# Two-layer encoder with attention, Hyena and Fourier mixing, and product-key experts

A Trainium2 kernel in raw Bass, and a series of changes to it. Each change is traced through the code, then its result is given.

Each of two layers normalises `x`, mixes tokens by attention, a Hyena long convolution and a Fourier branch, and then adds a product-key expert block whose tables `tab_u` and `tab_v` are streamed from DRAM. The sync engine loads 296 weight tiles per layer into the four slots of `raw`. ScalarE copies each half tile to `tab_hi`, GpSimd or VectorE subtracts to form `tab_lo`, and TensorE multiplies with both parts and raises `half_used`. Expert gates are built as matmuls of two one-hot matrices in `onehot`, and VectorE multiplies them into `work`, which `w_hi` and `w_lo` then split for the V product. Order between engines comes from explicit semaphores, and the waits built with `at` count from `layer * signal.per_layer`.

## The inputs

The reference program's inputs, by name, type and shape:

~~~text
x: float32 [1, 256, 1024]
norm1_g: float32 [2, 1024]
w_in: float32 [2, 1024, 1792]
q_norm_g: float32 [2, 64]
k_norm_g: float32 [2, 64]
hy_conv_w: float32 [2, 3, 768]
hy_conv_b: float32 [2, 768]
hy_w1: float32 [2, 17, 64]
hy_b1: float32 [2, 64]
hy_freq1: float32 [2, 64]
hy_w2: float32 [2, 64, 64]
hy_b2: float32 [2, 64]
hy_freq2: float32 [2, 64]
hy_w3: float32 [2, 64, 1024]
hy_bias: float32 [2, 2, 256]
fn_w: float32 [2, 4, 64, 64]
fn_b: float32 [2, 256]
mix_norm_g: float32 [2, 1024]
w_out: float32 [2, 1024, 1024]
norm2_g: float32 [2, 1024]
peer_w_query: float32 [2, 1024, 2048]
peer_sub_keys: float32 [2, 2, 8, 128, 128]
peer_u: float32 [2, 16384, 1024]
peer_v: float32 [2, 16384, 1024]
final_g: float32 [1024]
~~~

## The kernel

This version passes the check below. Parts that the changes do not touch are left out, as marked.

~~~python
from contextlib import ExitStack
import concourse.bass as bass
from concourse import mybir
ALU = mybir.AluOpType
ACT = mybir.ActivationFunctionType
AX = mybir.AxisListType
F32 = mybir.dt.float32
F32R = mybir.dt.float32r
U32 = mybir.dt.uint32
P = 128
DEPTH = 2
SEQ = 256
D = 1024
TB = SEQ // P
DT = D // P
HEAD = 64
HEADS, KV_HEADS = 8, 2
A_W, KV_W, HY_W, FN_W = 512, 128, 256, 256
QKV = A_W + 2 * KV_W
CT = (3 * HY_W + FN_W) // P
IN_COLS = QKV + CT * P
PH, KEYS, TOPK = 8, 128, 16
HP = 2 * PH
PICKS = PH * TOPK
EPS = 1e-6
NEG = -3.0e38
INV_2PI = 0.15915494309189535
ROUND = 12582912.0
TWO_PI = (6.28125, 0.0019350051879882812, 3.019916050561733e-07)
SIN_MAX = 3.1415925
PV = {"g1": 0, "g2": 8, "gm": 16, "cw": 24, "cb": 42, "hb": 48, "fb": 52, "b1": 54, "f1": 55, "b2": 56, "f2": 57}
PV_N = 58
PM = {"w1": 0, "w2": 64, "w3": 128, "fw": 1152}
PM_N = 1408
KC = {"ident": 0, "iota": 128, "ones": 256, "cos": 384, "sin": 512, "neg_half": 640, "not_first": 641, "iota16": 642}
KC_N = 658
CF = {"z": 0, "decay": 256, "sin0": 768, "cosn": 1280, "bc": 1536, "bs": 1664}
CF_N = 1792
CD = {"cos": 0, "sin": 512, "icos": 1024, "isin": 1536, "fc": 2048, "fs": 2560}
CD_N = 3072
FILTER_C, FILTER_M = 0, 1792
DFT, GAIN_QK = 3200, 6272
LOADED_AHEAD = 6912
SINE, FILT, FILT_SQ, F_SUM, F_DIF, F_RN = 6912, 7936, 9984, 12032, 13056, 14080
PROBS, PROBS_T, MIXED_SQ = 6912, 9984, 0
TAPS = 9984
SPEC = 14592
ROPE_TAB = 17152
XN = 19712
P_QKV, P_T, FN_U = 21760, 23296, 24844
CONV, Z_T, ROPE, QN = 25356, 26892, 27404, 28684
Q_T, K_T, FN_P = 29964, 30988, 31500
QUERY_T = 0
SUBKEYS = SPEC
CAND, EQ, SCORES = 24576, 26624, 28672
GUARD = 96
A0, B0, O0, Q0, U0, V0, TILES = 0, 8, 16, 24, 40, 168, 296
OUT_ORDER = (6, 7, 4, 5, 0, 1, 2, 3)
EARLY = 40
LO_POOL = 2 * (O0 + 8) + 2 * EARLY
LO_DVE = 2 * TILES - LO_POOL
DVE_STEPS = 51
class Signal:
    def __init__(self, sem, per_layer):
        self.sem, self.per_layer = sem, per_layer
def at(signal, layer, count):
    return signal.sem, layer * signal.per_layer + count
def hybrid_encoder(nc, x_in, w_proj, sub_keys, tab_u, tab_v, pvec, pmat, gain_qk, kconst, cfilter,
                   cdft, final_g, out):
    with ExitStack() as ctx:
        def sb(name, shape, dt=F32):
            return ctx.enter_context(nc.sbuf_tensor(name, shape, dt))
        def sig(name, per_layer):
            return Signal(ctx.enter_context(nc.semaphore(name)), per_layer)
# ... lines 75 to 89 left out
        ps = ctx.enter_context(nc.psum_tensor("ps", [P, 8, 512], F32))
# ... lines 91 to 94 left out
        def area(start, n):
            return workf[:, start:start + n]
# ... lines 97 to 103 left out
        def par(name, i=0, rows=P):
            return pv[0:rows, PV[name] + i:PV[name] + i + 1]
# ... lines 106 to 134 left out
        def mat(name):
            return dft[:, CD[name]:CD[name] + 512].rearrange("p (b f) -> p b f", b=TB)
# ... lines 137 to 164 left out
        eq = area(EQ, PICKS * TOPK).rearrange("p (n r) -> p n r", r=TOPK)
        v_top = onef[:, 0:512].rearrange("p (b k n) -> p b k n", b=TB, k=HP)
        i_top = onef[:, 512:1024].bitcast(U32).rearrange("p (b k n) -> p b k n", b=TB, k=HP)
        i_topf = onef[:, 1024:1536].rearrange("p (b k n) -> p b k n", b=TB, k=HP)
        best = onef[:, 1536:1792].rearrange("p (b h n) -> p b h n", b=TB, h=PH)
        pos = onef[:, 1792:2048].bitcast(U32).rearrange("p (b n) -> p b n", b=TB)
        place_u = onef[:, 0:256].bitcast(U32).rearrange("p (s n) -> p s n", s=2)
        place_f = onef[:, 256:512].rearrange("p (s n) -> p s n", s=2)
        const_in = sig("const_in", 0)
        x_landed = sig("x_landed", 0)
        params_in = sig("params_in", 64)
        dft_in = sig("dft_in", 16)
        gqk_in = sig("gqk_in", 16)
# ... lines 178 to 245 left out
        scores_act = sig("scores_act", 4)
        scores_dve = sig("scores_dve", 4)
        best_done = sig("best_done", 1)
        gate_exp = sig("gate_exp", 1)
        topk_done = sig("topk_done", 1)
        picksT_ready = sig("picksT_ready", 1)
        picksT_done = sig("picksT_done", 1)
        gelu_done = sig("gelu_done", 64)
        hot_i = sig("hot_i", 64)
        hot_j = sig("hot_j", 64)
        hot_pool = sig("hot_pool", 64)
        gates_ready = sig("gates_ready", 64)
        weighted = sig("weighted", 64)
        whi_done = sig("whi_done", 128)
        wlo_done = sig("wlo_done", 128)
        layer_done = sig("layer_done", 1)
        fin = sig("fin", 0)
# ... lines 263 to 265 left out
        def settled(eng):
            eng.drain()
        def half(buf, n, h, width=512):
            return buf[:, n % buf.shape[1], h * width:(h + 1) * width]
        def lo_count(n, h):
            if n < Q0:
                return lo_pool, 2 * n + h + 1
            return lo_dve, 2 * (n - Q0) + h + 1
        LO_U = 2 * (U0 - Q0 - EARLY)
        LO_V = 2 * (V0 - Q0 - EARLY)
        LO_E = 2 * Q0
        @block.sync
        def _(sp):
            def load_params(layer):
                sp.dma_start(pv[:, :], pvec[layer, :, :]).then_inc(params_in.sem, 16)
                sp.dma_start(fc, cfilter[:, :]).then_inc(params_in.sem, 16)
                sp.dma_start(fm[:, 0:704], pmat[layer, :, 0:704]).then_inc(params_in.sem, 16)
                sp.dma_start(fm[:, 704:1408], pmat[layer, :, 704:1408]).then_inc(params_in.sem, 16)
                sp.dma_start(dft, cdft[:, :]).then_inc(dft_in.sem, 16)
                sp.dma_start(gqk, gain_qk[layer, :, :]).then_inc(gqk_in.sem, 16)
            def load_channels(layer, k):
                sp.dma_start(raw[:, k % 4, :], w_proj[layer, k * P:(k + 1) * P, 0:D])\
                  .then_inc(raw_in[k % 4].sem, 16)
            sp.dma_start(x[:, :, :], x_in.rearrange("(b p) d -> p b d", p=P)).then_inc(x_landed.sem, 16)
            sp.dma_start(kc[:, :], kconst[:, :]).then_inc(const_in.sem, 16)
            load_params(0)
            for k in range(4):
                load_channels(0, k)
            with sp.Fori(0, DEPTH) as l:
                following = (l + 1) % DEPTH
                def slot_free(n):
                    signal, count = lo_count(n - 4, 1)
                    sp.wait_ge(*at(signal, l, count))
                for k in range(4, DT):
                    slot_free(A0 + k)
                    load_channels(l, k)
                for k in range(DT):
                    slot_free(B0 + k)
                    sp.dma_start(raw[:, k % 4, 0:QKV], w_proj[l, k * P:(k + 1) * P, D:D + QKV]).then_inc(raw_in[k % 4].sem, 16)
                for n, c in enumerate(OUT_ORDER):
                    slot_free(O0 + n)
                    sp.dma_start(raw[:, n % 4, :], w_proj[l, c * P:(c + 1) * P, IN_COLS:IN_COLS + D]).then_inc(raw_in[n % 4].sem, 16)
                for n in range(16):
                    slot_free(Q0 + n)
                    if n == 4:
                        sp.wait_ge(*at(hyena_done, l, 2))
                        sp.dma_start(subk, sub_keys[l, :, :]).then_inc(subk_in.sem, 16)
                    k, c = n // 2, n % 2
                    sp.dma_start(raw[:, n % 4, :], w_proj[l, k * P:(k + 1) * P, IN_COLS + (c + 1) * D:IN_COLS + (c + 2) * D])\
                      .then_inc(raw_in[n % 4].sem, 16)
                for n in range(4):
                    slot_free(U0 + n)
                    sp.dma_start(raw[:, n, :], tab_u[l, n, :, :]).then_inc(raw_in[n].sem, 16)
                def stream(i, table, signal, offset):
                    for s in range(4):
                        j = i * 4 + s
                        sp.wait_ge(*at(signal, l, j * 2 + offset - 6))
                        sp.dma_start(raw[:, s, :], table[l, j, :, :]).then_inc(raw_in[s].sem, 16)
                with sp.Fori(1, EARLY // 4 + 1) as i:
                    stream(i, tab_u, lo_pool, LO_E)
                with sp.Fori(EARLY // 4 + 1, 32) as i:
                    stream(i, tab_u, lo_dve, LO_U)
                with sp.Fori(0, 12) as i:
                    stream(i, tab_v, lo_dve, LO_V)
                sp.wait_ge(*at(whi_done, l, LOADED_AHEAD // SEQ + 1))
                sp.wait_ge(*at(wlo_done, l, LOADED_AHEAD // SEQ + 1))
                load_params(following)
                with sp.Fori(12, 32) as i:
                    stream(i, tab_v, lo_dve, LO_V)
                for k in range(4):
                    sp.wait_ge(*at(lo_dve, l, LO_DVE + 2 * (k - 3)))
                    load_channels(following, k)
            sp.wait_ge(layer_done.sem, DEPTH + 1)
            sp.dma_start(area(8192, D), final_g[:, :]).then_inc(fg_in.sem, 16)
            sp.wait_ge(fin.sem, 1)
            sp.dma_start(out.rearrange("(b p) d -> p b d", p=P), xn).then_inc(out_written.sem, 16)
            sp.wait_ge(out_written.sem, 16)
            sp.wait_ge(params_in.sem, (DEPTH + 1) * 64)
            sp.wait_ge(dft_in.sem, (DEPTH + 1) * 16)
            sp.wait_ge(gqk_in.sem, (DEPTH + 1) * 16)
            for s in range(4):
                sp.wait_ge(raw_in[s].sem, DEPTH * raw_in[s].per_layer + 16)
        @block.tensor
        def _(pe):
            mm, tr = nc.tensor.matmul, nc.tensor.transpose
            pe.wait_ge(const_in.sem, 16)
            with pe.Fori(0, DEPTH) as l:
                def in_halves(n, h):
                    pe.wait_ge(*at(hi_done, l, 2 * n + h + 1))
                    signal, count = lo_count(n, h)
                    pe.wait_ge(*at(signal, l, count))
                pe.wait_ge(layer_done.sem, l + 1)
                pe.wait_ge(*at(params_in, l, 64))
                mm(ps[0:64, 0, 0:256], fm[0:17, PM["w1"]:PM["w1"] + 64], fc[0:17, CF["z"]:CF["z"] + 256],
                   start=True, stop=True).then_inc(mlp_ready.sem, 1)
                def transpose_x(done):
                    pe.wait_ge(*at(xn_done, l, done))
                    for k in range(DT):
                        for b in range(TB):
                            last = tr(ps[:, 4 + k // 2, (k % 2) * 256 + b * P:(k % 2) * 256 + (b + 1) * P],
                                      xn[:, b, k * P:(k + 1) * P], ident)
                        if k % 2:
                            last.then_inc(xT_ready.sem, 1)
                def channels(k):
                    for h in range(2):
                        in_halves(A0 + k, h)
                        for c in range(4 * h, 4 * h + 4):
# ... lines 373 to 378 left out
                            last = mm(bank, lo, x_hi[:, k, :], start=False, stop=(k == DT - 1), skip_group_check=True)
                        last.then_inc(half_used.sem, 1)
                transpose_x(2)
                pe.wait_ge(*at(h_hi, l, 8))
# ... lines 383 to 386 left out
                mm(ps[:, 4, 0:256], fm[0:64, PM["w2"]:PM["w2"] + P], f_h1,
                   start=True, stop=True).then_inc(mlp_ready.sem, 1)
                channels(1)
                channels(2)
# ... lines 391 to 404 left out
                pe.wait_ge(*at(sumdif_done, l, 1))
                pe.wait_ge(*at(dft_in, l, 16))
                for n, (m, c, src, bank) in enumerate((
                        (mat("cos"), 0, f_sum, 4), (mat("cos"), P, f_sum, 5), (sin0, 0, f_dif, 7),
# ... lines 409 to 454 left out
                def hyena_inverse(o):
                    pe.wait_ge(*at(y_spec_done, l, o + 1))
                    for c in range(2):
                        for n, name in enumerate(("icos", "isin")):
                            for f in range(2):
                                last = mm(ps[:, 0, c * 256:(c + 1) * 256], y_spec[:, n, f, c * P:(c + 1) * P],
                                          mat(name)[:, f, :], start=(n + f == 0), stop=(n + f == 2))
                    last.then_inc(y_ready.sem, 1)
# ... lines 463 to 500 left out
                def attention_transposes(u):
                    pe.wait_ge(*at(probs_done, l, u + 1))
                    for kb in range(TB):
                        for s in range(4):
                            last = tr(ps[:, 4 + 2 * (u % 2) + kb, s * P:(s + 1) * P],
                                      probs[:, u % 2, s, kb * P:(kb + 1) * P], ident)
                    last.then_inc(pT_ready.sem, 1)
# ... lines 508 to 549 left out
                for n, c in enumerate(OUT_ORDER):
# ... lines 551 to 555 left out
                    for h in range(2):
                        in_halves(O0 + n, h)
                        hi, lo = half(tab_hi, O0 + n, h), half(tab_lo, O0 + n, h)
                        for b in range(TB):
# ... lines 560 to 563 left out
                            last = mm(bank, x_lo[:, c, tok], hi, start=False, stop=final)
                        last.then_inc(half_used.sem, 1)
                transpose_x(4)
                pe.wait_ge(*at(h_hi, l, 16))
                pe.wait_ge(*at(h_lo, l, 16))
                for n in range(16):
                    k, part = n // 2, n % 2
                    for h in range(2):
                        in_halves(Q0 + n, h)
                        for c in range(4):
# ... lines 574 to 580 left out
                            last = mm(bank, lo, x_hi[:, k, :], start=False, stop=(k == DT - 1), skip_group_check=True)
                        last.then_inc(half_used.sem, 1)
                pe.wait_ge(*at(subk_in, l, 16))
                pe.wait_ge(*at(query_act, l, 4))
# ... lines 585 to 591 left out
                pe.wait_ge(*at(scores_dve, l, 2))
                def u_product(i, first, signal, offset):
                    for s in range(4):
                        j = i * 4 + s
# ... lines 596 to 598 left out
                        for h in range(2):
                            pe.wait_ge(*at(hi_done, l, j * 2 + 2 * U0 + h + 1))
                            pe.wait_ge(*at(signal, l, j * 2 + offset + h + 1))
                            for k in range(4):
                                col = slice(k * P, (k + 1) * P)
# ... lines 604 to 606 left out
                                last = mm(bank, lo, x_hi[:, 4 * h + k, :], start=False, stop=(h + k == 4))
                            last.then_inc(half_used.sem, 1)
                u_product(0, True, lo_pool, LO_E)
                with pe.Fori(1, EARLY // 4) as i:
# ... lines 611 to 616 left out
                        last = tr(ps[:, 4 + n // 2, (n % 2) * 256 + b * P:(n % 2) * 256 + (b + 1) * P],
                                  chosen[:, n, b, :], ident)
                last.then_inc(picksT_ready.sem, 1)
                def gates(i, first):
                    for s in range(2):
                        n = i * 2 + s
                        pe.wait_ge(*at(hot_pool, l, n + 1))
                        pe.wait_ge(*at(hot_j, l, n + 1))
                        if not first:
                            pe.wait_ge(*at(weighted, l, n - 1))
                        for t in range(4):
                            last = mm(ps[:, 2 + s, t * P:(t + 1) * P], onehot[:, s, 0, t, :], onehot[:, s, 1, t, :],
                                      start=True, stop=True)
                        last.then_inc(gates_ready.sem, 1)
                gates(0, True)
                with pe.Fori(1, 32) as i:
                    gates(i, False)
                pe.wait_ge(*at(picksT_done, l, 1))
                def v_product(i, first, final):
                    for s in range(4):
                        j = i * 4 + s
                        pe.wait_ge(*at(whi_done, l, j + 1))
                        pe.wait_ge(*at(wlo_done, l, j + 1))
                        for h in range(2):
                            pe.wait_ge(*at(hi_done, l, j * 2 + 2 * V0 + h + 1))
                            pe.wait_ge(*at(lo_dve, l, j * 2 + LO_V + h + 1))
                            hi, lo = half(tab_hi, s, h), half(tab_lo, s, h)
                            for b in range(TB):
                                tok = slice(b * P, (b + 1) * P)
                                bank = ps[:, 4 + 2 * b + h, :]
                                mm(bank, w_hi[:, s % 2, tok], lo, start=(first and s == 0), stop=False,
                                   skip_group_check=True)
                                mm(bank, w_hi[:, s % 2, tok], hi, start=False, stop=False, skip_group_check=True)
                                last = mm(bank, w_lo[:, s % 2, tok], hi, start=False, stop=(final and s == 3),
                                          skip_group_check=True)
                            last.then_inc(half_used.sem, 1)
                v_product(0, True, False)
                with pe.Fori(1, 31) as i:
# ... lines 655 to 657 left out
        def _(act):
            fn = nc.scalar.activation
            act.wait_ge(x_landed.sem, 16)
            with act.Fori(0, DEPTH) as l:
                def upper(n, h, width=512):
                    if n >= 2:
                        act.wait_ge(*at(half_used, l, 2 * n + h - 3))
                    if h == 0:
                        act.wait_ge(*at(raw_in[n % 4], l, 16 * (n // 4 + 1)))
                    fn(half(tab_hi, n, h, width), half(raw, n, h, width), ACT.Copy).then_inc(hi_done.sem, 1)
                def square_sums():
                    for b in range(TB):
                        fn(x_lo[:, b * 4:(b + 1) * 4, :], x[:, b, :].rearrange("p (k t) -> p k t", k=4), ACT.Square,
                           accum_out=ss[:, b:b + 1]).then_inc(sq_sum.sem, 1)
                def transposed_upper(gain, ready):
                    for k in range(DT):
                        if k % 2 == 0:
                            act.wait_ge(*at(xT_ready, l, ready + k // 2 + 1))
                        fn(x_hi[:, k, :], ps[:, 4 + k // 2, (k % 2) * 256:(k % 2) * 256 + 256], ACT.Copy,
                           scale=par(gain, k)).then_inc(h_hi.sem, 1)
                act.wait_ge(layer_done.sem, l + 1)
                square_sums()
# ... lines 680 to 682 left out
                upper(1, 1)
                act.wait_ge(*at(params_in, l, 64))
                transposed_upper("g1", 0)
                act.wait_ge(*at(sine_arg, l, 1))
# ... lines 687 to 700 left out
                act.wait_ge(*at(f_norm_ready, l, 1))
                fn(f_rn, ps[:, 6, :], ACT.Sqrt, bias=EPS).then_inc(f_root_done.sem, 1)
                upper(7, 0)
                upper(7, 1)
# ... lines 705 to 728 left out
                def z_transposed(o):
                    act.wait_ge(*at(zT_ready, l, o + 1))
                    fn(z_t, ps[:, 0, :].rearrange("p (b c) -> p b c", b=TB), ACT.Copy).then_inc(zT_done.sem, 1)
# ... lines 732 to 740 left out
                def probs_transposed(u):
                    act.wait_ge(*at(pT_ready, l, u + 1))
                    fn(probs_t[:, u, 0, :, :], ps[:, 4 + 2 * (u % 2), :].rearrange("p (s q) -> p s q", q=P),
                       ACT.Copy).then_inc(pT_act.sem, 1)
                def attention_out(b):
                    act.wait_ge(*at(attn_ready, l, 2 * b + 2))
                    fn(mixed_sq[:, 0:4, b * P:(b + 1) * P], ps[:, 3, :].rearrange("p (k q) -> p k q", k=4),
                       ACT.Square).then_inc(attn_sq.sem, 1)
                    for k in range(4):
                        last = fn(x_hi[:, k, b * P:(b + 1) * P], ps[:, 3, k * P:(k + 1) * P], ACT.Copy,
                                  scale=par("gm", k))
                    last.then_inc(mix_hi.sem, 1)
# ... lines 753 to 792 left out
                upper(Q0, 1)
                act.wait_ge(*at(half_used, l, 2 * Q0))
                for b in range(TB):
                    act.wait_ge(*at(out_added, l, 4 + b + 1))
# ... lines 797 to 805 left out
                upper(U0, 1)
                act.wait_ge(*at(half_used, l, 2 * U0))
                for g in range(4):
                    fn(query_t[:, 2 * g:2 * g + 2, :], ps[:, g, :].rearrange("p (k t) -> p k t", k=2),
                       ACT.Copy).then_inc(query_act.sem, 1)
                upper(U0 + 1, 0)
                upper(U0 + 1, 1)
                for g in range(4):
                    act.wait_ge(*at(scores_ready, l, 4 + g + 1))
                    fn(scores[:, 1, 4 * g:4 * g + 4, :], ps[:, 4 + g, :].rearrange("p (k n) -> p k n", k=4),
                       ACT.Copy).then_inc(scores_act.sem, 1)
                def u_upper(i, s):
                    for h in range(2):
                        act.wait_ge(*at(half_used, l, i * 8 + 2 * (U0 + s) + h - 3))
                        if h == 0:
                            act.wait_ge(*at(raw_in[s], l, i * 16 + 16 * (U0 // 4 + 1)))
                        fn(half(tab_hi, s, h), half(raw, s, h), ACT.Copy).then_inc(hi_done.sem, 1)
                def gelu(n, bank):
                    act.wait_ge(*at(half_used, l, n * 4 + 2 * U0 + 4))
                    fn(work[:, bass.ds(2 * n, 2), :], ps[:, bank, :].rearrange("p (k t) -> p k t", k=2),
                       ACT.Gelu).then_inc(gelu_done.sem, 1)
                def u_quad(i):
                    u_upper(i, 0)
                    u_upper(i, 1)
                    gelu(i * 2 - 1, 1)
                    u_upper(i, 2)
                    u_upper(i, 3)
                    gelu(i * 2, 0)
                u_upper(0, 2)
                u_upper(0, 3)
                gelu(0, 0)
                with act.Fori(1, 8) as i:
                    u_quad(i)
                act.wait_ge(*at(best_done, l, 1))
                fn(best.rearrange("p b h n -> p (b h n)"), best.rearrange("p b h n -> p (b h n)"),
                   ACT.Exp).then_inc(gate_exp.sem, 1)
                with act.Fori(8, GUARD // 4) as i:
                    u_quad(i)
                act.wait_ge(*at(topk_done, l, 1))
                with act.Fori(GUARD // 4, 32) as i:
                    u_quad(i)
                gelu(63, 1)
                def v_quad(i):
                    for s in range(4):
                        for h in range(2):
                            act.wait_ge(*at(half_used, l, i * 8 + 2 * (V0 + s) + h - 3))
                            if h == 0:
                                act.wait_ge(*at(raw_in[s], l, i * 16 + 16 * (V0 // 4 + 1)))
                            else:
                                fn(w_hi[:, s % 2, :], work[:, i * 4 + s, :], ACT.Copy).then_inc(whi_done.sem, 1)
                            fn(half(tab_hi, s, h), half(raw, s, h), ACT.Copy).then_inc(hi_done.sem, 1)
                act.wait_ge(*at(weighted, l, 64))
                with act.Fori(0, 32) as i:
                    v_quad(i)
            act.wait_ge(layer_done.sem, DEPTH + 1)
            for b in range(TB):
                fn(x_lo[:, b * 4:(b + 1) * 4, :], x[:, b, :].rearrange("p (k t) -> p k t", k=4), ACT.Square,
                   accum_out=ss[:, b:b + 1]).then_inc(sq_sum.sem, 1)
        @block.gpsimd
        def _(pool):
            tt = nc.gpsimd.tensor_tensor
            pool.wait_ge(const_in.sem, 16)
            with pool.Fori(0, DEPTH) as l:
                def inverse_root(n, dst, src, width):
                    pool.wait_ge(*at(mean_sq, l, n))
                    tt(dst, src, neg_half.broadcast_to([P, width]), ALU.pow).then_inc(inv_root.sem, 1)
                def lower(n, h, width=512):
                    if n >= 2:
                        pool.wait_ge(*at(half_used, l, 2 * n + h - 3))
                    pool.wait_ge(*at(hi_done, l, 2 * n + h + 1))
                    tt(half(tab_lo, n, h, width), half(raw, n, h, width), half(tab_hi, n, h, width).bitcast(F32),
                       ALU.subtract).then_inc(lo_pool.sem, 1)
                pool.wait_ge(layer_done.sem, l + 1)
                inverse_root(1, rinv, ms, 2)
                for n in range(A0, B0):
                    lower(n, 0)
                    lower(n, 1)
                pool.wait_ge(*at(gqk_in, l, 16))
                g5 = gqk.rearrange("p (h a e d) -> p h a e d", h=10, a=2, e=2)
                for b in range(TB):
# ... lines 886 to 893 left out
                for n in range(B0, O0):
                    lower(n, 0, 384)
                    lower(n, 1, 384)
                pool.wait_ge(*at(conv_taps, l, 1))
                tt(conv, conv, tap1, ALU.add).then_inc(pool_step.sem, 1)
                pool.wait_ge(*at(pool_step, l, 1))
                tt(conv, conv, tap2, ALU.add).then_inc(conv_done.sem, 1)
                inverse_root(2, r20, ms20, 20)
                pool.wait_ge(*at(qn_done, l, 1))
                pool.wait_ge(*at(rope_tab_done, l, 1))
                rot5 = rot.rearrange("p (b h a e d) -> p b h a e d", b=TB, h=10, a=2, e=2)
                qn5 = qn.rearrange("p (b h a e d) -> p b h a e d", b=TB, h=10, a=2, e=2)
# ... lines 906 to 918 left out
                def u_lower(i):
                    for s in range(4):
                        for h in range(2):
                            pool.wait_ge(*at(half_used, l, i * 8 + 2 * (U0 + s) + h - 3))
                            pool.wait_ge(*at(hi_done, l, i * 8 + 2 * (U0 + s) + h + 1))
                            tt(half(tab_lo, s, h), half(raw, s, h), half(tab_hi, s, h).bitcast(F32),
                               ALU.subtract).then_inc(lo_pool.sem, 1)
                with pool.Fori(0, EARLY // 4) as i:
                    u_lower(i)
                def scale_hot(i):
                    for s in range(2):
                        n = i * 2 + s
                        pool.wait_ge(*at(hot_i, l, n + 1))
                        tt(onehot[:, s, 0, :, :], onehot[:, s, 0, :, :],
                           picks[:, 2, bass.ds(n * 4, 4)].rearrange("p (t a) -> p t a", a=1).broadcast_to([P, 4, P]),
                           ALU.mult).then_inc(hot_pool.sem, 1)
                with pool.Fori(0, 32) as i:
                    scale_hot(i)
            pool.wait_ge(mean_sq.sem, DEPTH * 4 + 1)
            tt(rinv, ms, neg_half.broadcast_to([P, 2]), ALU.pow).then_inc(inv_root.sem, 1)
        @block.vector
        def _(dve):
            v = nc.vector
            dve.wait_ge(x_landed.sem, 16)
            v.memset(small[:, 127:128], 0.0).then_inc(layer_done.sem, 1)
            dve.wait_ge(const_in.sem, 16)
            with dve.Fori(0, DEPTH) as l:
                count = [0]
                def link(ins):
                    count[0] += 1
                    ins.then_inc(dve_step.sem, 1)
                    dve.wait_ge(*at(dve_step, l, count[0]))
                def norm_scale(n):
                    dve.wait_ge(*at(sq_sum, l, 2 * n + 2))
                    v.tensor_scalar(ms, ss, 1.0 / D, EPS, ALU.mult, ALU.add).then_inc(mean_sq.sem, 1)
                    dve.wait_ge(*at(inv_root, l, (1, 4)[n]))
                    for b in range(TB):
                        v.tensor_scalar(xn[:, b, :], x[:, b, :], rinv[:, b:b + 1], None, ALU.mult)\
                            .then_inc(xn_done.sem, 1)
                def transposed_lower(gain, done):
                    for k in range(DT):
                        if k % 2 == 0:
                            dve.wait_ge(*at(h_hi, l, done + k + 2))
                        v.scalar_tensor_tensor(x_lo[:, k, :], ps[:, 4 + k // 2, (k % 2) * 256:(k % 2) * 256 + 256],
                                               par(gain, k), x_hi[:, k, :].bitcast(F32), ALU.mult, ALU.subtract)\
                            .then_inc(h_lo.sem, 1)
# ... lines 965 to 973 left out
                norm_scale(0)
                dve.wait_ge(*at(params_in, l, 64))
                sine_argument(0, 0)
                transposed_lower("g1", 0)
# ... lines 978 to 1003 left out
                v.tensor_copy(fn_m.rearrange("p m q c -> p (m q c)"), ps[:, 5, :]).then_inc(fn_m_done.sem, 1)
                dve.wait_ge(*at(half_used, l, 2 * (B0 + DT)))
                for n in range(4):
                    v.tensor_copy(p_qkv[:, n // 2, (n % 2) * 384:(n % 2) * 384 + 384], ps[:, 4 + n, 0:384])\
# ... lines 1008 to 1060 left out
                def softmax_scale(u):
                    g = u % 2
                    dve.wait_ge(*at(exp_done, l, u + 1))
                    link(v.reciprocal(rrs[:, 4 * g:4 * g + 4], rs[:, 4 * g:4 * g + 4]))
                    v.tensor_tensor(probs[:, g, :, :], probs[:, g, :, :],
                                    rrs[:, 4 * g:4 * g + 4].rearrange("p (s a) -> p s a", a=1)
                                    .broadcast_to([P, 4, 256]), ALU.mult).then_inc(probs_done.sem, 1)
                def probs_transposed(u):
                    dve.wait_ge(*at(pT_ready, l, u + 1))
                    v.tensor_copy(probs_t[:, u, 1, :, :],
                                  ps[:, 5 + 2 * (u % 2), :].rearrange("p (s q) -> p s q", q=P))\
                        .then_inc(pT_dve.sem, 1)
                def mixed_lower(n, parts):
                    dve.wait_ge(*at(mix_hi, l, n))
                    for k, tok, src in parts:
                        last = v.scalar_tensor_tensor(x_lo[:, k, tok], src, par("gm", k),
                                                      x_hi[:, k, tok].bitcast(F32), ALU.mult, ALU.subtract)
                    last.then_inc(mix_lo.sem, 1)
                def attention_lower(n, b):
                    mixed_lower(n, [(k, slice(b * P, (b + 1) * P), ps[:, 3, k * P:(k + 1) * P]) for k in range(4)])
# ... lines 1081 to 1115 left out
                def lower(n, h):
                    dve.wait_ge(*at(half_used, l, 2 * n + h - 3))
                    dve.wait_ge(*at(hi_done, l, 2 * n + h + 1))
                    v.tensor_tensor(half(tab_lo, n, h), half(raw, n, h), half(tab_hi, n, h).bitcast(F32),
                                    ALU.subtract).then_inc(lo_dve.sem, 1)
                for n in range(Q0, U0):
                    lower(n, 0)
                    lower(n, 1)
                dve.wait_ge(*at(half_used, l, 2 * U0))
                for g in range(4):
                    v.tensor_copy(query_t[:, 8 + 2 * g:10 + 2 * g, :],
# ... lines 1127 to 1157 left out
                v.tensor_tensor(bests, bests, ssg.rearrange("p (n a) -> p n a", a=1).broadcast_to([P, 16, 16]),
                                ALU.subtract).then_inc(best_done.sem, 1)
                for b in range(TB):
                    link(v.tensor_single_scalar(place_u[:, 0, :], pos[:, b, :], 4, op=ALU.logical_shift_right))
# ... lines 1162 to 1177 left out
                def u_lower(i):
                    for s in range(4):
                        for h in range(2):
                            dve.wait_ge(*at(half_used, l, i * 8 + 2 * (U0 + s) + h - 3))
                            dve.wait_ge(*at(hi_done, l, i * 8 + 2 * (U0 + s) + h + 1))
                            v.tensor_tensor(half(tab_lo, s, h), half(raw, s, h), half(tab_hi, s, h).bitcast(F32),
                                            ALU.subtract).then_inc(lo_dve.sem, 1)
                settled(dve)
                with dve.Fori(EARLY // 4, 32) as i:
                    u_lower(i)
                dve.wait_ge(*at(picksT_ready, l, 1))
                link(v.tensor_copy(picks[:, 0:2, :], ps[:, 4, :].rearrange("p (n t) -> p n t", n=2)))
                v.tensor_copy(picks[:, 2, :], ps[:, 5, 0:256]).then_inc(picksT_done.sem, 1)
                dve.wait_ge(*at(picksT_done, l, 1))
                dve.wait_ge(*at(gelu_done, l, 64))
                def hot(i, s, side, signal, early):
                    n = i * 2 + s
                    if not early:
                        dve.wait_ge(*at(gates_ready, l, n - 1))
                    v.tensor_tensor(onehot[:, s, side, :, :],
                                    iota.rearrange("p (a c) -> p a c", a=1).broadcast_to([P, 4, P]),
                                    picks[:, side, bass.ds(n * 4, 4)].rearrange("p (t a) -> p t a", a=1)
                                    .broadcast_to([P, 4, P]), ALU.is_equal).then_inc(signal.sem, 1)
                def weigh(n, s):
                    dve.wait_ge(*at(gates_ready, l, n + 1))
                    cell = work[:, :, bass.ds(n * 4, 4)]
                    v.tensor_tensor(cell, ps[:, 2 + s, :].rearrange("p (t j) -> p j t", t=4), cell, ALU.mult)\
                        .then_inc(weighted.sem, 1)
                def gate_body(i, first):
                    hot(i, 0, 0, hot_i, first)
                    hot(i, 0, 1, hot_j, first)
                    if not first:
                        weigh(i * 2 - 1, 1)
                    hot(i, 1, 0, hot_i, first)
                    hot(i, 1, 1, hot_j, first)
                    weigh(i * 2, 0)
                gate_body(0, True)
                with dve.Fori(1, 32) as i:
                    gate_body(i, False)
                weigh(63, 1)
                settled(dve)
                with dve.Fori(0, 32) as i:
                    for s in range(4):
                        for h in range(2):
                            dve.wait_ge(*at(half_used, l, i * 8 + 2 * (V0 + s) + h - 3))
                            dve.wait_ge(*at(hi_done, l, i * 8 + 2 * (V0 + s) + h + 1))
                            v.tensor_tensor(half(tab_lo, s, h), half(raw, s, h), half(tab_hi, s, h).bitcast(F32),
                                            ALU.subtract).then_inc(lo_dve.sem, 1)
                            if h == 1:
                                dve.wait_ge(*at(whi_done, l, i * 4 + s + 1))
                                v.tensor_tensor(w_lo[:, s % 2, :], work[:, i * 4 + s, :],
                                                w_hi[:, s % 2, :].bitcast(F32), ALU.subtract).then_inc(wlo_done.sem, 1)
                dve.wait_ge(*at(half_used, l, 2 * TILES))
                v.tensor_tensor(x[:, :, :].rearrange("p b d -> p (b d)"), ps[:, 4:8, :].rearrange("p k n -> p (k n)"),
                                x[:, :, :].rearrange("p b d -> p (b d)"), ALU.add).then_inc(layer_done.sem, 1)
                assert count[0] == dve_step.per_layer, f"dve_step counts {count[0]} per layer"
                dve.wait_ge(*at(layer_done, l, 2))
            dve.wait_ge(sq_sum.sem, DEPTH * 4 + 2)
            v.tensor_scalar(ms, ss, 1.0 / D, EPS, ALU.mult, ALU.add).then_inc(mean_sq.sem, 1)
            dve.wait_ge(inv_root.sem, DEPTH * 4 + 1)
            dve.wait_ge(fg_in.sem, 16)
            for b in range(TB):
# ... lines 1240 to 1242 left out
def constants():
    import numpy as np
    f32 = np.float32
    kc = np.zeros((P, KC_N), f32)
    kc[:, KC["ident"]:KC["ident"] + P] = np.eye(P)
    kc[:, KC["iota"]:KC["iota"] + P] = np.arange(P)
    kc[:, KC["ones"]:KC["ones"] + P] = 1.0
    row = np.repeat(np.arange(SEQ // 64), 64).astype(f32)
    col = np.tile(np.arange(64), SEQ // 64).astype(f32)
    inv = (f32(10000.0) ** (-np.arange(16, dtype=f32) / f32(16))).astype(f32)
    ang = np.stack([row[:, None] * inv, col[:, None] * inv], axis=1)
    cos = np.stack([np.cos(ang), np.cos(ang)], axis=2).reshape(TB, P, 64)
    sin = np.stack([-np.sin(ang), np.sin(ang)], axis=2).reshape(TB, P, 64)
    kc[:, KC["cos"]:KC["cos"] + 128] = cos.transpose(1, 0, 2).reshape(P, 128)
    kc[:, KC["sin"]:KC["sin"] + 128] = sin.transpose(1, 0, 2).reshape(P, 128)
    kc[:, KC["neg_half"]] = -0.5
    kc[:, KC["not_first"]] = 1.0
    kc[0, KC["not_first"]] = 0.0
    kc[:, KC["iota16"]:KC["iota16"] + 16] = np.arange(16)
    def tiles(m):
        return m.reshape(TB, P, -1).transpose(1, 0, 2).reshape(P, -1)
    cf = np.zeros((P, CF_N), f32)
    t = np.linspace(0.0, 1.0, SEQ, dtype=f32)[:, None]
    bands = np.arange(1, 9, dtype=f32)
    a = (f32(2.0 * np.pi) * t * bands).astype(f32)
    z = np.concatenate([t, np.sin(a), np.cos(a)], axis=-1)
    cf[0:17, CF["z"]:CF["z"] + 256] = z.T
    rates = np.linspace(-np.log(1e-2) / 1.5, -np.log(1e-2) / 0.3, HY_W, dtype=f32)
    cf[:, CF["decay"]:CF["decay"] + 512] = tiles(np.exp(-t * rates))
    n = np.arange(SEQ)
    w = 2 * np.pi * ((n[:, None] * n[None, :]) % 512) / 512
    nyq = (-1.0) ** n
    c, s = np.cos(w), np.sin(w)
    cf[:, CF["sin0"]:CF["sin0"] + 512] = tiles(s)
    cn = c[:, 0:P].copy()
    cn[:, 0] = nyq
    cf[:, CF["cosn"]:CF["cosn"] + 256] = tiles(cn)
    k = np.arange(64)
    wk = 2 * np.pi * ((k[:, None] * k[None, :]) % 64) / 64
    for g in range(2):
        cf[g * 64:(g + 1) * 64, CF["bc"] + g * 64:CF["bc"] + (g + 1) * 64] = np.cos(wk) / 128.0
        cf[g * 64:(g + 1) * 64, CF["bs"] + g * 64:CF["bs"] + (g + 1) * 64] = -np.sin(wk) / 128.0
    cd = np.zeros((P, CD_N), f32)
    sp = -s.copy()
    sp[:, 0] = nyq
    ic = c * (2.0 / 512)
    ic[0, :] = 1.0 / 512
    isn = -s * (2.0 / 512)
    isn[0, :] = nyq / 512
    wl = 2 * np.pi * ((n[:, None] * n[None, :]) % SEQ) / SEQ
    for name, m in (("cos", c), ("sin", sp), ("icos", ic), ("isin", isn), ("fc", np.cos(wl)), ("fs", np.sin(wl))):
        cd[:, CD[name]:CD[name] + 512] = tiles(m)
    return kc, cf, cd
def layouts(i):
# ... lines 1297 to 1300 left out
    def cols(v, k):
        return v.reshape(DEPTH, k, P).transpose(0, 2, 1)
# ... lines 1303 to 1317 left out
        pmat[:, h * 64:(h + 1) * 64, 1152 + q * P + h * 64:1152 + q * P + (h + 1) * 64] = a["fn_w"][:, g]
    gqk = np.concatenate([np.tile(a["q_norm_g"], (1, 8)), np.tile(a["k_norm_g"], (1, 2))], axis=1)
    gqk = np.ascontiguousarray(np.broadcast_to(gqk[:, None, :], (DEPTH, P, 640)))
    subk = np.ascontiguousarray(a["peer_sub_keys"].transpose(0, 4, 2, 1, 3).reshape(DEPTH, P, HP * KEYS))
    tu = np.ascontiguousarray(a["peer_u"].reshape(DEPTH, P, P, DT, P).transpose(0, 2, 4, 3, 1).reshape(DEPTH, P, P, D))
    tv = np.ascontiguousarray(a["peer_v"].reshape(DEPTH, P, P, D).transpose(0, 2, 1, 3))
    w_proj = np.concatenate([a["w_in"][:, :, QKV:], a["w_in"][:, :, :QKV], a["w_out"], a["peer_w_query"]], axis=2)
    kc, cf, cd = constants()
    return {
        "x_in": a["x"].reshape(SEQ, D), "w_proj": w_proj,
        "sub_keys": subk, "tab_u": tu, "tab_v": tv, "pvec": pvec, "pmat": pmat, "gain_qk": gqk, "kconst": kc,
        "cfilter": cf, "cdft": cd,
        "final_g": np.ascontiguousarray(np.broadcast_to(a["final_g"][None, :], (P, D))),
    }
def kernel(**inputs):
    import concourse.bacc as bacc
# ... lines 1334 to 1336 left out
    args = [nc.dram_tensor(name, v.shape, mybir.dt.from_np(v.dtype), kind="ExternalInput").ap()
            for name, v in arrays.items()]
    out = nc.dram_tensor("out", (SEQ, D), F32, kind="ExternalOutput").ap()
# ... lines 1340 to 1343 left out
~~~

## The check

Each version is built for the chip and then run in the instruction-level simulator with its race detector on. The run must end, and the outputs must be finite and agree with the reference within bounds. A version can fail by a data race (a PSUM bank conflict among them), a semaphore race, a deadlock, NaN or inf, wrong values, a read of memory that it has not written, or a refusal by the build. The simulator fills memory that was never written with NaN and refuses most reads of bytes that still belong to an earlier tile.

## Change 1, to the kernel above

~~~diff
--- before.py
+++ after.py
@@ -340,11 +340,6 @@
             sp.wait_ge(fin.sem, 1)
             sp.dma_start(out.rearrange("(b p) d -> p b d", p=P), xn).then_inc(out_written.sem, 16)
             sp.wait_ge(out_written.sem, 16)
-            sp.wait_ge(params_in.sem, (DEPTH + 1) * 64)
-            sp.wait_ge(dft_in.sem, (DEPTH + 1) * 16)
-            sp.wait_ge(gqk_in.sem, (DEPTH + 1) * 16)
-            for s in range(4):
-                sp.wait_ge(raw_in[s].sem, DEPTH * raw_in[s].per_layer + 16)
         @block.tensor
         def _(pe):
             mm, tr = nc.tensor.matmul, nc.tensor.transpose
~~~

The change removes the sync engine's closing waits on `params_in`, `dft_in`, `gqk_in` and the four `raw_in` semaphores, leaving the wait on `out_written` as the last. Two things are to be checked: whether the loads issued ahead in the last layer may still be in flight when the program ends, and whether those loads touch no bytes that the final normalisation and the store of `xn` use.

`load_params` runs once before the loop and once in each of two layers, so `params_in` ends at 192. Its readers wait on `at(params_in, l, 64)`, which is 64 and then 128. `dft_in` and `gqk_in` end at 48 against waits of 16 and 32, and the last four `load_channels(following, k)` have no reader. No remaining wait names this third set, but the store of `xn` follows it on the same queue and the same 16 DMA engines, and each engine's increment lands only after its earlier writes, so the wait for `out_written` at 16 covers it. No engine waits for its own counts, and the output does not depend on it: `out_written` must reach 16, and the Trainium skill's page "DMA: Bandwidth & Descriptors" states that the full 16 means all data landed.

The set writes `pv`, `raw` and the `work` columns from `FILTER_C` = 0 up to `GAIN_QK` + 640 = 6912. The final gains lie in `area(8192, D)`, `xn` starts at `XN` = 19712, and the last squares go to `x_lo`. None of these overlaps the set. Earlier readers below 6912 are also clear: `whi_done` and `wlo_done` at 28 cover 28 × 256 = 7168 columns.

Verdict: it passes the check.

Result: the version passed the check.

## Change 2, on top of change 1

~~~diff
--- before.py
+++ after.py
@@ -316,23 +316,25 @@
                 for n in range(4):
                     slot_free(U0 + n)
                     sp.dma_start(raw[:, n, :], tab_u[l, n, :, :]).then_inc(raw_in[n].sem, 16)
-                def stream(i, table, signal, offset):
+                def stream(i, table, start, signal, offset):
                     for s in range(4):
                         j = i * 4 + s
+                        sp.wait_ge(*at(hi_done, l, j * 2 + 2 * start - 6))
                         sp.wait_ge(*at(signal, l, j * 2 + offset - 6))
                         sp.dma_start(raw[:, s, :], table[l, j, :, :]).then_inc(raw_in[s].sem, 16)
                 with sp.Fori(1, EARLY // 4 + 1) as i:
-                    stream(i, tab_u, lo_pool, LO_E)
+                    stream(i, tab_u, U0, lo_pool, LO_E)
                 with sp.Fori(EARLY // 4 + 1, 32) as i:
-                    stream(i, tab_u, lo_dve, LO_U)
+                    stream(i, tab_u, U0, lo_dve, LO_U)
                 with sp.Fori(0, 12) as i:
-                    stream(i, tab_v, lo_dve, LO_V)
+                    stream(i, tab_v, V0, lo_dve, LO_V)
                 sp.wait_ge(*at(whi_done, l, LOADED_AHEAD // SEQ + 1))
                 sp.wait_ge(*at(wlo_done, l, LOADED_AHEAD // SEQ + 1))
                 load_params(following)
                 with sp.Fori(12, 32) as i:
-                    stream(i, tab_v, lo_dve, LO_V)
+                    stream(i, tab_v, V0, lo_dve, LO_V)
                 for k in range(4):
+                    sp.wait_ge(*at(hi_done, l, 2 * (TILES + k - 3)))
                     sp.wait_ge(*at(lo_dve, l, LO_DVE + 2 * (k - 3)))
                     load_channels(following, k)
             sp.wait_ge(layer_done.sem, DEPTH + 1)
~~~

Before each streamed table load and each load of the next layer's channels, the sync engine now also waits on `hi_done`. Two things are to be checked: whether each `hi_done` count names both halves of the tile that last held that `raw` slot, and whether ScalarE can always reach that count without needing the load that is being held back.

ScalarE raises `hi_done` once per half tile, and `U0` = 40, `V0` = 168 and `TILES` = 296 are all multiples of the four `raw` slots. Tile `start + j` reuses the slot of tile `start + j - 4`, whose second half is copy 2 * (start + j - 4) + 2, which equals `j * 2 + 2 * start - 6`. For the first four V tiles these are U tiles 164 to 167. For channel k of the next layer the old tile is 292 + k, giving `2 * (TILES + k - 3)`. The Trainium skill's page "PSUM — Partial Sum Buffer" states that ScalarE's queue is strict FIFO, so each count names both halves.

The wait below each new one asks for the `tab_lo` subtraction of the same old half. For V tile j = 4, `lo_dve` must reach 210, and that subtraction itself waits on `hi_done` at 338, the very count the new line awaits. Every subtraction in the two `u_lower` functions and in VectorE's V loop waits for its own half in the same way. The old line therefore already held each load until ScalarE's copy had ended, and the new wait holds back nothing more.

Verdict: it passes the check.

Result: the version passed the check.

## Change 3, to the kernel above

~~~diff
--- before.py
+++ after.py
@@ -851,10 +851,10 @@
                             act.wait_ge(*at(half_used, l, i * 8 + 2 * (V0 + s) + h - 3))
                             if h == 0:
                                 act.wait_ge(*at(raw_in[s], l, i * 16 + 16 * (V0 // 4 + 1)))
-                            else:
+                            fn(half(tab_hi, s, h), half(raw, s, h), ACT.Copy).then_inc(hi_done.sem, 1)
+                            if h == 0:
+                                act.wait_ge(*at(weighted, l, 64))
                                 fn(w_hi[:, s % 2, :], work[:, i * 4 + s, :], ACT.Copy).then_inc(whi_done.sem, 1)
-                            fn(half(tab_hi, s, h), half(raw, s, h), ACT.Copy).then_inc(hi_done.sem, 1)
-                act.wait_ge(*at(weighted, l, 64))
                 with act.Fori(0, 32) as i:
                     v_quad(i)
             act.wait_ge(layer_done.sem, DEPTH + 1)
~~~

In `v_quad`, ScalarE now copies `w_hi` after the first half of `tab_hi` rather than before the second, and the wait on `weighted` moves next to that copy. Two things are to be checked: whether TensorE has finished both halves of the tile that last used `w_hi[:, s % 2, :]` when it is rewritten, and whether every read of `work` there still follows the last `weigh`.

`w_hi[:, s % 2, :]` has two slots, so tile j rewrites what tile j - 2 used. In `v_product` TensorE reads `w_hi[:, s % 2, tok]` in both passes of `for h in range(2)` and raises `half_used` after each. ScalarE's wait at `h == 0` comes to 2 * (V0 + j) - 3 = 2 * (V0 + j - 2) + 1, the first half of tile j - 2 only. The count for its second half is awaited at `h == 1`, which now comes after the copy into `w_hi`.

The first clash is at i = 0, s = 2. The wait is 337, the first half of tile 168, and the `raw_in` and `weighted` waits say nothing about TensorE's second pass. The matmuls of that pass read `w_hi[:, 0, tok]` while ScalarE overwrites it, which is a data race.

`gate_body(0, True)` weighs once, the 31 loop trips twice each, and `weigh(63, 1)` once: 64 in all. The wait on `at(weighted, l, 64)` stands directly before each copy, so the reads of `work` do follow the last `weigh`.

Verdict: it fails with a data race.

Result: the version failed with a data race.

~~~text
RaceCondition: Single-core race (core 0)
WRITE(w_hi) without proper synchronization with prior op READ(w_hi) which is PE instruction #4356, but this WRITE is only synchronized with PE instructions through #4354.
Prior Instruction I-3020 :  PE Matmult out=[dt.float32@ps_set+2560:[[4096, 128], [1, 512]]] in=[dt.float32r@tab_hi_set+512:[[2048, 128], [1, 512]], dt.float32r@w_hi_set:[[512, 128], [1, 128]]] start_tensor_calc=False stop_tensor_calc=False tile_size=(128, 128) tile_position=(0, 0) 
Current Instruction I-4408 : ACT Activation out=[dt.float32r@w_hi_set:[[512, 128], [1, 256]]] in=[dt.float32@work_set:R[Activation_tmp_4406][[32768, 128], [1, 256]], 0, 1, 0] func=ActivationFunctionType.Copy  update:S[whi_done]++1
~~~

## Change 4, on top of change 2

~~~diff
--- before.py
+++ after.py
@@ -65,7 +65,7 @@
         self.sem, self.per_layer = sem, per_layer
 def at(signal, layer, count):
     return signal.sem, layer * signal.per_layer + count
-def hybrid_encoder(nc, x_in, w_proj, sub_keys, tab_u, tab_v, pvec, pmat, gain_qk, kconst, cfilter,
+def hybrid_encoder(nc, x_in, w_in, w_out, w_query, sub_keys, tab_u, tab_v, pvec, pmat, gain_qk, kconst, cfilter,
                    cdft, final_g, out):
     with ExitStack() as ctx:
         def sb(name, shape, dt=F32):
@@ -284,7 +284,7 @@
                 sp.dma_start(dft, cdft[:, :]).then_inc(dft_in.sem, 16)
                 sp.dma_start(gqk, gain_qk[layer, :, :]).then_inc(gqk_in.sem, 16)
             def load_channels(layer, k):
-                sp.dma_start(raw[:, k % 4, :], w_proj[layer, k * P:(k + 1) * P, 0:D])\
+                sp.dma_start(raw[:, k % 4, :], w_in[layer, k * P:(k + 1) * P, QKV:IN_COLS])\
                   .then_inc(raw_in[k % 4].sem, 16)
             sp.dma_start(x[:, :, :], x_in.rearrange("(b p) d -> p b d", p=P)).then_inc(x_landed.sem, 16)
             sp.dma_start(kc[:, :], kconst[:, :]).then_inc(const_in.sem, 16)
@@ -294,6 +294,7 @@
             with sp.Fori(0, DEPTH) as l:
                 following = (l + 1) % DEPTH
                 def slot_free(n):
+                    sp.wait_ge(*at(hi_done, l, 2 * (n - 3)))
                     signal, count = lo_count(n - 4, 1)
                     sp.wait_ge(*at(signal, l, count))
                 for k in range(4, DT):
@@ -301,17 +302,17 @@
                     load_channels(l, k)
                 for k in range(DT):
                     slot_free(B0 + k)
-                    sp.dma_start(raw[:, k % 4, 0:QKV], w_proj[l, k * P:(k + 1) * P, D:D + QKV]).then_inc(raw_in[k % 4].sem, 16)
+                    sp.dma_start(raw[:, k % 4, 0:QKV], w_in[l, k * P:(k + 1) * P, 0:QKV]).then_inc(raw_in[k % 4].sem, 16)
                 for n, c in enumerate(OUT_ORDER):
                     slot_free(O0 + n)
-                    sp.dma_start(raw[:, n % 4, :], w_proj[l, c * P:(c + 1) * P, IN_COLS:IN_COLS + D]).then_inc(raw_in[n % 4].sem, 16)
+                    sp.dma_start(raw[:, n % 4, :], w_out[l, c * P:(c + 1) * P, :]).then_inc(raw_in[n % 4].sem, 16)
                 for n in range(16):
                     slot_free(Q0 + n)
                     if n == 4:
                         sp.wait_ge(*at(hyena_done, l, 2))
                         sp.dma_start(subk, sub_keys[l, :, :]).then_inc(subk_in.sem, 16)
                     k, c = n // 2, n % 2
-                    sp.dma_start(raw[:, n % 4, :], w_proj[l, k * P:(k + 1) * P, IN_COLS + (c + 1) * D:IN_COLS + (c + 2) * D])\
+                    sp.dma_start(raw[:, n % 4, :], w_query[l, k * P:(k + 1) * P, c * D:(c + 1) * D])\
                       .then_inc(raw_in[n % 4].sem, 16)
                 for n in range(4):
                     slot_free(U0 + n)
@@ -1220,7 +1221,7 @@
                             dve.wait_ge(*at(hi_done, l, i * 8 + 2 * (V0 + s) + h + 1))
                             v.tensor_tensor(half(tab_lo, s, h), half(raw, s, h), half(tab_hi, s, h).bitcast(F32),
                                             ALU.subtract).then_inc(lo_dve.sem, 1)
-                            if h == 1:
+                            if h == 0:
                                 dve.wait_ge(*at(whi_done, l, i * 4 + s + 1))
                                 v.tensor_tensor(w_lo[:, s % 2, :], work[:, i * 4 + s, :],
                                                 w_hi[:, s % 2, :].bitcast(F32), ALU.subtract).then_inc(wlo_done.sem, 1)
@@ -1318,10 +1319,9 @@
     subk = np.ascontiguousarray(a["peer_sub_keys"].transpose(0, 4, 2, 1, 3).reshape(DEPTH, P, HP * KEYS))
     tu = np.ascontiguousarray(a["peer_u"].reshape(DEPTH, P, P, DT, P).transpose(0, 2, 4, 3, 1).reshape(DEPTH, P, P, D))
     tv = np.ascontiguousarray(a["peer_v"].reshape(DEPTH, P, P, D).transpose(0, 2, 1, 3))
-    w_proj = np.concatenate([a["w_in"][:, :, QKV:], a["w_in"][:, :, :QKV], a["w_out"], a["peer_w_query"]], axis=2)
     kc, cf, cd = constants()
     return {
-        "x_in": a["x"].reshape(SEQ, D), "w_proj": w_proj,
+        "x_in": a["x"].reshape(SEQ, D), "w_in": a["w_in"], "w_out": a["w_out"], "w_query": a["peer_w_query"],
         "sub_keys": subk, "tab_u": tu, "tab_v": tv, "pvec": pvec, "pmat": pmat, "gain_qk": gqk, "kconst": kc,
         "cfilter": cf, "cdft": cd,
         "final_g": np.ascontiguousarray(np.broadcast_to(a["final_g"][None, :], (P, D))),
~~~

The kernel now takes `w_in`, `w_out` and `w_query` instead of `w_proj`, `slot_free` also waits on `hi_done`, and VectorE computes `w_lo` at `h == 0`. Two things are to be checked: whether TensorE's reads of `w_lo[:, s % 2, :]` have ended before its earlier write, and whether VectorE's earlier wait on `whi_done` can always be satisfied.

TensorE reads `w_lo[:, s % 2, tok]` in both halves of tile j - 2. VectorE's own wait at `h == 0`, 2 * (V0 + j) - 3, covers only the first half. Before writing `w_lo`, however, it waits on `at(whi_done, l, i * 4 + s + 1)`. ScalarE raises that in the `else:` branch, at `h == 1`, after awaiting `half_used` at 2 * (V0 + j) - 2, both halves of tile j - 2. The Trainium skill's page "TensorE: Matmul & The Clock Gate" states that matmuls complete in program order, so that count ends every such read.

To raise `whi_done` for tile j, ScalarE needs `raw_in` of tile j and TensorE's tile j - 2. TensorE needs `tab_lo` and `w_lo` of tile j - 2, which VectorE issued two tiles earlier. The load needs tile j - 4. None of these waits on VectorE's second half of tile j.

`slot_free` asks `hi_done` for 2 * (n - 3), both halves of tile n - 4, which the awaited subtraction already required. The new sources keep the same columns: `QKV:IN_COLS` is 768 to 1792, width 1024.

Verdict: it passes the check.

Result: the version passed the check.

## Change 5, to the kernel above

~~~diff
--- before.py
+++ after.py
@@ -59,7 +59,7 @@
 EARLY = 40
 LO_POOL = 2 * (O0 + 8) + 2 * EARLY
 LO_DVE = 2 * TILES - LO_POOL
-DVE_STEPS = 51
+DVE_STEPS = 50
 class Signal:
     def __init__(self, sem, per_layer):
         self.sem, self.per_layer = sem, per_layer
@@ -168,6 +168,7 @@
         i_topf = onef[:, 1024:1536].rearrange("p (b k n) -> p b k n", b=TB, k=HP)
         best = onef[:, 1536:1792].rearrange("p (b h n) -> p b h n", b=TB, h=PH)
         pos = onef[:, 1792:2048].bitcast(U32).rearrange("p (b n) -> p b n", b=TB)
+        dist = x_hi[:, 0:4, :].rearrange("p (s a) t -> p s (a t)", s=2).rearrange("p s (t c) -> p s t c", t=4)
         place_u = onef[:, 0:256].bitcast(U32).rearrange("p (s n) -> p s n", s=2)
         place_f = onef[:, 256:512].rearrange("p (s n) -> p s n", s=2)
         const_in = sig("const_in", 0)
@@ -249,11 +250,12 @@
         gate_exp = sig("gate_exp", 1)
         topk_done = sig("topk_done", 1)
         picksT_ready = sig("picksT_ready", 1)
-        picksT_done = sig("picksT_done", 1)
+        picksT_done = sig("picksT_done", 2)
         gelu_done = sig("gelu_done", 64)
         hot_i = sig("hot_i", 64)
+        dist_done = sig("dist_done", 64)
+        abs_done = sig("abs_done", 64)
         hot_j = sig("hot_j", 64)
-        hot_pool = sig("hot_pool", 64)
         gates_ready = sig("gates_ready", 64)
         weighted = sig("weighted", 64)
         whi_done = sig("whi_done", 128)
@@ -620,7 +622,7 @@
                 def gates(i, first):
                     for s in range(2):
                         n = i * 2 + s
-                        pe.wait_ge(*at(hot_pool, l, n + 1))
+                        pe.wait_ge(*at(hot_i, l, n + 1))
                         pe.wait_ge(*at(hot_j, l, n + 1))
                         if not first:
                             pe.wait_ge(*at(weighted, l, n - 1))
@@ -845,6 +847,24 @@
                 with act.Fori(GUARD // 4, 32) as i:
                     u_quad(i)
                 gelu(63, 1)
+                def absolute(n, s):
+                    act.wait_ge(*at(dist_done, l, n + 1))
+                    fn(dist[:, s, :, :], dist[:, s, :, :].bitcast(F32), ACT.Abs).then_inc(abs_done.sem, 1)
+                def one_hot_j(n, s, first=False):
+                    if not first:
+                        act.wait_ge(*at(gates_ready, l, n - 1))
+                    act.wait_ge(*at(abs_done, l, n + 1))
+                    fn(onehot[:, s, 1, :, :], dist[:, s, :, :].bitcast(F32), ACT.Relu, scale=-1.0, bias=1.0)\
+                        .then_inc(hot_j.sem, 1)
+                absolute(0, 0)
+                absolute(1, 1)
+                one_hot_j(0, 0, True)
+                with act.Fori(1, 32) as i:
+                    absolute(i * 2, 0)
+                    one_hot_j(i * 2 - 1, 1)
+                    absolute(i * 2 + 1, 1)
+                    one_hot_j(i * 2, 0)
+                one_hot_j(63, 1)
                 def v_quad(i):
                     for s in range(4):
                         for h in range(2):
@@ -925,15 +945,19 @@
                                ALU.subtract).then_inc(lo_pool.sem, 1)
                 with pool.Fori(0, EARLY // 4) as i:
                     u_lower(i)
-                def scale_hot(i):
+                def distances(i, first):
                     for s in range(2):
                         n = i * 2 + s
-                        pool.wait_ge(*at(hot_i, l, n + 1))
-                        tt(onehot[:, s, 0, :, :], onehot[:, s, 0, :, :],
-                           picks[:, 2, bass.ds(n * 4, 4)].rearrange("p (t a) -> p t a", a=1).broadcast_to([P, 4, P]),
-                           ALU.mult).then_inc(hot_pool.sem, 1)
-                with pool.Fori(0, 32) as i:
-                    scale_hot(i)
+                        if not first:
+                            pool.wait_ge(*at(hot_j, l, n - 1))
+                        tt(dist[:, s, :, :], iota.rearrange("p (a c) -> p a c", a=1).broadcast_to([P, 4, P]),
+                           picks[:, 1, bass.ds(n * 4, 4)].rearrange("p (t a) -> p t a", a=1).broadcast_to([P, 4, P]),
+                           ALU.subtract).then_inc(dist_done.sem, 1)
+                pool.wait_ge(*at(half_used, l, 2 * V0))
+                pool.wait_ge(*at(picksT_done, l, 2))
+                distances(0, True)
+                with pool.Fori(1, 32) as i:
+                    distances(i, False)
             pool.wait_ge(mean_sq.sem, DEPTH * 4 + 1)
             tt(rinv, ms, neg_half.broadcast_to([P, 2]), ALU.pow).then_inc(inv_root.sem, 1)
         @block.vector
@@ -1186,30 +1210,29 @@
                 with dve.Fori(EARLY // 4, 32) as i:
                     u_lower(i)
                 dve.wait_ge(*at(picksT_ready, l, 1))
-                link(v.tensor_copy(picks[:, 0:2, :], ps[:, 4, :].rearrange("p (n t) -> p n t", n=2)))
+                v.tensor_copy(picks[:, 0:2, :], ps[:, 4, :].rearrange("p (n t) -> p n t", n=2))\
+                    .then_inc(picksT_done.sem, 1)
                 v.tensor_copy(picks[:, 2, :], ps[:, 5, 0:256]).then_inc(picksT_done.sem, 1)
-                dve.wait_ge(*at(picksT_done, l, 1))
+                dve.wait_ge(*at(picksT_done, l, 2))
                 dve.wait_ge(*at(gelu_done, l, 64))
-                def hot(i, s, side, signal, early):
+                def hot(i, s, early):
                     n = i * 2 + s
                     if not early:
                         dve.wait_ge(*at(gates_ready, l, n - 1))
-                    v.tensor_tensor(onehot[:, s, side, :, :],
-                                    iota.rearrange("p (a c) -> p a c", a=1).broadcast_to([P, 4, P]),
-                                    picks[:, side, bass.ds(n * 4, 4)].rearrange("p (t a) -> p t a", a=1)
-                                    .broadcast_to([P, 4, P]), ALU.is_equal).then_inc(signal.sem, 1)
+                    for t in range(4):
+                        last = v.tensor_scalar(onehot[:, s, 0, t, :], iota, picks[:, 0, bass.ds(n * 4 + t, 1)],
+                                               picks[:, 2, bass.ds(n * 4 + t, 1)], ALU.is_equal, ALU.mult)
+                    last.then_inc(hot_i.sem, 1)
                 def weigh(n, s):
                     dve.wait_ge(*at(gates_ready, l, n + 1))
                     cell = work[:, :, bass.ds(n * 4, 4)]
                     v.tensor_tensor(cell, ps[:, 2 + s, :].rearrange("p (t j) -> p j t", t=4), cell, ALU.mult)\
                         .then_inc(weighted.sem, 1)
                 def gate_body(i, first):
-                    hot(i, 0, 0, hot_i, first)
-                    hot(i, 0, 1, hot_j, first)
+                    hot(i, 0, first)
                     if not first:
                         weigh(i * 2 - 1, 1)
-                    hot(i, 1, 0, hot_i, first)
-                    hot(i, 1, 1, hot_j, first)
+                    hot(i, 1, first)
                     weigh(i * 2, 0)
                 gate_body(0, True)
                 with dve.Fori(1, 32) as i:
~~~

GpSimd now computes index distances in `dist`, ScalarE turns them into the second one-hot, and VectorE builds the gate-scaled first one-hot itself. Two things are to be checked: whether each `dist` slot, which lies in `x_hi`, has no pending reader when GpSimd writes it, and whether TensorE's unchanged `picksT_done` wait, with two increments per layer, still leaves both `picks` copies finished before `v_product` overwrites their banks.

The two `dist` slots are blocks 0–1 and 2–3 of `x_hi`, last used as matmul operands by the U products. GpSimd waits on `at(half_used, l, 2 * V0)`, 336, every half through the last U tile. Later, `distances` for n waits on `hot_j` at n - 1, so `one_hot_j` for n - 2, the slot's last reader, has ended, and it had itself waited for the in-place `absolute`. ScalarE issues `one_hot_j` for 2i - 2 before `absolute(i * 2, 0)`, and for 2i - 1 before `absolute(i * 2 + 1, 1)`, exactly the counts GpSimd needs, so neither engine blocks the other.

`picks[:, 0:2, :]` is copied from bank 4 and `picks[:, 2, :]` from bank 5, with one increment each. TensorE's wait is 2l + 1, which the first copy satisfies, and `v_product` writes bank 5 at `h == 1`. But every `gates` call precedes it and waits on `hot_i`, and VectorE's first `hot` follows `dve.wait_ge(*at(picksT_done, l, 2))`. Both copies are therefore finished. One `link` fewer matches `DVE_STEPS = 50`.

Verdict: it passes the check.

Result: the version passed the check.
